# A change to a kernel

A Trainium2 kernel in raw Bass. Each change is traced through the code before it is run; then its result is given, and at the end why.

## The inputs

From the reference program:

~~~python
D_MODEL = 1024
BATCH = 1
SEQ = 512
DEPTH = 1
DEC_BATCH = 1
DEC_SEQ = 64
PAST_LEN = 512
CHUNK = 64
HEAD_DIM = 64
SWA_HEADS = 8
SWA_KV_HEADS = 2
SWA_GROUP = SWA_HEADS // SWA_KV_HEADS
WINDOW = 128
WINDOW_CHUNKS = WINDOW // CHUNK
SB_HEADS = 8
SB_BLOCK = 128
N_BUCKETS = 32
MAX_DISTANCE = 128
D_FF = 4 * D_MODEL
EPS = 1e-6
NEG_INF = -1e30
SWA_Q = SWA_HEADS * HEAD_DIM
SWA_KV = SWA_KV_HEADS * HEAD_DIM
SB_W = SB_HEADS * HEAD_DIM
D_IN = SWA_Q + 2 * SWA_KV + 3 * SB_W + 2 * D_MODEL
SPLITS = (SWA_Q, SWA_Q + SWA_KV, SWA_Q + 2 * SWA_KV, SWA_Q + 2 * SWA_KV + SB_W,
          SWA_Q + 2 * SWA_KV + 2 * SB_W, SWA_Q + 2 * SWA_KV + 3 * SB_W)
kernel_name = "streaming_swa_sink_stickbreak_hybrid_step"
_drawn_inputs = setup_inputs
def setup_inputs(seed: int = 0) -> dict:
    key = jax.random.key(seed)
    ks = jax.random.split(key, 20)
    f = jnp.float32
    def nrm(k, shape, scale):
        return jax.random.normal(k, shape, f) * scale
    swa_cache = min(WINDOW, PAST_LEN)
    return {
        "x_prompt": nrm(ks[0], (BATCH, SEQ, D_MODEL), 1.0),
        "x_sample": nrm(ks[1], (DEC_BATCH, DEC_SEQ, D_MODEL), 1.0),
        "cache_swa_k": nrm(ks[2], (DEPTH, DEC_BATCH, swa_cache, SWA_KV_HEADS, HEAD_DIM), 1.0),
        "cache_swa_v": nrm(ks[3], (DEPTH, DEC_BATCH, swa_cache, SWA_KV_HEADS, HEAD_DIM), 1.0),
        "cache_sb_k": nrm(ks[4], (DEPTH, DEC_BATCH, PAST_LEN, SB_HEADS, HEAD_DIM), 1.0),
        "cache_sb_v": nrm(ks[5], (DEPTH, DEC_BATCH, PAST_LEN, SB_HEADS, HEAD_DIM), 1.0),
        "rel_bias_table": nrm(ks[6], (N_BUCKETS, SWA_HEADS), 0.1),
        "g_norm1": 1.0 + nrm(ks[7], (DEPTH, D_MODEL), 0.05),
        "w_in": nrm(ks[8], (DEPTH, D_MODEL, D_IN), D_MODEL ** -0.5),
        "swa_sinks": nrm(ks[9], (DEPTH, SWA_HEADS), 0.5),
        "w_proj_a": nrm(ks[10], (DEPTH, SWA_Q, D_MODEL), SWA_Q ** -0.5),
        "w_proj_b": nrm(ks[11], (DEPTH, SB_W, D_MODEL), SB_W ** -0.5),
        "w_out": nrm(ks[12], (DEPTH, D_MODEL, D_MODEL), D_MODEL ** -0.5),
        "g_norm2": 1.0 + nrm(ks[13], (DEPTH, D_MODEL), 0.05),
        "w_up": nrm(ks[14], (DEPTH, D_MODEL, D_FF), D_MODEL ** -0.5),
        "w_down": nrm(ks[15], (DEPTH, D_FF, D_MODEL), D_FF ** -0.5),
        "g_final": 1.0 + nrm(ks[16], (D_MODEL,), 0.05),
    }
def setup_inputs(seed=0):
    import zlib
    import numpy as np
    out = dict(_drawn_inputs(seed))
    spreads = {}
    factors = {'cache_sb_k': 2.857, 'rel_bias_table': 8.0, 'swa_sinks': 8.0}
    for name, (base, spread) in spreads.items():
        noise = np.random.default_rng([zlib.crc32(name.encode()), seed]).standard_normal(out[name].shape)
        drawn = base * np.exp(spread * noise) if base else spread * noise
        out[name] = __import__('jax').numpy.asarray(drawn.astype(out[name].dtype))
    for name, factor in factors.items():
        out[name] = (out[name] * factor).astype(out[name].dtype)
    return out
~~~

## The kernel

This version passes the check below. Parts that the changes do not touch are left out, as marked.

~~~python
from contextlib import ExitStack
import numpy as np
import concourse.bass as bass
from concourse import mybir
F32 = mybir.dt.float32
F32R = mybir.dt.float32r
BF16 = mybir.dt.bfloat16
I32 = mybir.dt.int32
ALU = mybir.AluOpType
ACT = mybir.ActivationFunctionType
P = 128
D = 1024
KT = D // P
SEQ, NEW = 512, 64
TOK = SEQ + NEW
HALF = TOK // 2
TT = SEQ // P
PAST, WIN, CH = 512, 128, 64
HD, SBH, SWH, KVH = 64, 8, 8, 2
# ... lines 20 to 25 left out
QA, KA, VA, QB, KB, VB = 0, 4, 5, 6, 10, 14
# ... lines 27 to 31 left out
def width(t):
    return P if t < TT else NEW
def build(nc, x_prompt, x_sample, cache_swa_k, cache_swa_v, cache_sb_k, cache_sb_v, rel_table, g1, w_in, sinks,
          w_pa, w_pb, w_out, g2, w_up, w_down, gf, consts, onehot, y_prompt, y_sample, p_swa_k, p_swa_v,
          p_sb_k, p_sb_v, s_swa_k, s_swa_v, s_sb_k, s_sb_v):
    with ExitStack() as ctx:
        def sem(name):
            return ctx.enter_context(nc.semaphore(name))
# ... lines 40 to 48 left out
        w_hi = keep("w_hi", [P, 4, KT, P], F32R)
        w_lo = keep("w_lo", [P, 4, KT, P], F32R)
        raw = keep("raw", [P, 2, KT, 2 * P])
        a_hi = keep("a_hi", [P, KT, TOK], F32R)
        a_lo = keep("a_lo", [P, KT, TOK], F32R)
        xoff = top[0]
        xT = keep("xT", [P, KT, TOK])
        rms = keep("rms", [P, TOK])
        ident = keep("ident", [P, P])
# ... lines 58 to 60 left out
        mask2 = keep("mask2", [P, 2 * P], BF16)
        smask = keep("smask", [P, 4 * NEW], BF16)
        gcol = keep("gcol", [P, 2 * KT])
# ... lines 64 to 66 left out
        ss = keep("ss", [P, 8])
# ... lines 68 to 75 left out
        def work(name, shape, off, dt=F32):
            return at(name, shape, dt, wk + off)
        qkvT = work("qkvT", [P, QKV, TOK], 0)
        sp_hi = work("sp_hi", [P, SBW], 32256, F32R)
        sp_lo = work("sp_lo", [P, SBW], 37888, F32R)
        oa_hi = work("oa_hi", [P, 4, TOK], 43520, F32R)
        oa_lo = work("oa_lo", [P, 4, TOK], 43520 + 9216, F32R)
        gate = work("gate", [P, KT, TOK], 43520)
        m_a = work("m_a", [P, KT, TOK], 61952)
        ob_hi = work("ob_hi", [P, 4, TOK], 80384, F32R)
        ob_lo = work("ob_lo", [P, 4, TOK], 80384 + 9216, F32R)
# ... lines 87 to 94 left out
        qa_st = at("qa_st", [P, 2, 4, TOK], F32R, xoff)
# ... lines 96 to 103 left out
        va_st = work("va_st", [P, 6, KVH, 2, HD], 91648, F32R)
        vaR = work("vaR", [P, 3, P], 97792)
        kaR = work("kaR", [P, 2, P], 99328)
        ckaR = work("ckaR", [P, P], 100352)
        frow = work("frow", [SWH, RELS], 94976)
        oneh = work("oneh", [NB, RELS], 97024)
# ... lines 110 to 115 stand in the diff
        mg = work("mg", [P, 2, 2, TOK], 0)
        h_hi = work("h_hi", [P, KT, TOK], 0, F32R)
        h_lo = work("h_lo", [P, KT, TOK], 18432, F32R)
        sq_sum = work("sq_sum", [P, TOK], 36864)
        sq = work("sq", [P, 2, TOK], 39168)
        up_t = work("up_t", [P, 2, TOK], 43776)
        up_f = work("up_f", [P, 2, TOK], 48384)
        x_out = work("x_out", [P, TT + 1, D], 52992)
        gf_b = work("gf_b", [P, D], 73472)
        rrep2 = work("rrep2", [P, TT + 1, P], 77568)
        pan = ctx.enter_context(nc.psum_tensor("pan", [P, 2, 2, 512], F32))
        att = ctx.enter_context(nc.psum_tensor("att", [P, 4, 512], F32))
        x_spill = nc.dram_tensor("x_spill", [P, KT, TOK], F32, kind="Internal").ap()
        rel_rows = nc.dram_tensor("rel_rows", [SWH, RELS], F32, kind="Internal").ap()
        toep = nc.dram_tensor("toep", [P, SWH, RELS], F32, kind="Internal").ap()
        raw_in = [sem("raw_in0"), sem("raw_in1")]
# ... lines 132 to 138 stand in the diff
        xT_out, xT_ready, h_hi_ready, h_ready = sem("xT_out"), sem("xT_ready"), sem("h_hi_ready"), sem("h_ready")
        ss_ready, ss_out, mean_ready, root_ready, rtok_ready = sem("ss_ready"), sem("ss_out"), sem("mean_ready"), sem("root_ready"), sem("rtok_ready")
        rrep_ready, rms_out, rms_ready = sem("rrep_ready"), sem("rms_out"), sem("rms_ready")
        spilled = sem("spilled")
        frow_out, frow_ready, rows_out, toep_out, bias_in = sem("frow_out"), sem("frow_ready"), sem("rows_out"), sem("toep_out"), sem("bias_in")
        ca_in = sem("ca_in")
        va_out, va_hi = sem("va_out"), sem("va_hi")
        sw_staged, sc_out, max_ready = sem("sw_staged"), sem("sc_out"), sem("max_ready")
        negm_ready, snk_ready, exp_ready, den_ready, rden_ready = sem("negm_ready"), sem("snk_ready"), sem("exp_ready"), sem("den_ready"), sem("rden_ready")
        qa_hi_ready, ka_hi_ready, pT_split = sem("qa_hi_ready"), sem("ka_hi_ready"), sem("pT_split")
        p_ready, pT_out, pT_ready, swo_out, swo_hi, swo_taken = sem("p_ready"), sem("pT_out"), sem("pT_ready"), sem("swo_out"), sem("swo_hi"), sem("swo_taken")
        krows_out, vrows_out, vrows_ready, krows_ready = sem("krows_out"), sem("vrows_out"), sem("vrows_ready"), sem("krows_ready")
        csb_in, ckT_out, ckT_ready = sem("csb_in"), sem("ckT_out"), sem("ckT_ready")
        z_out, nabs_ready, e_ready, l_ready = sem("z_out"), sem("nabs_ready"), sem("e_ready"), sem("l_ready")
        sp_ready, sp_hi_ready, sp_split, tail_out, a_ready = sem("sp_ready"), sem("sp_hi_ready"), sem("sp_split"), sem("tail_out"), sem("a_ready")
        sbo_out, sbo_hi, sbo_taken = sem("sbo_out"), sem("sbo_hi"), sem("sbo_taken")
        kq_hi_ready, kq_ready, v_hi_ready, v_ready = sem("kq_hi_ready"), sem("kq_ready"), sem("v_hi_ready"), sem("v_ready")
        sp_added = sem("sp_added")
        a_hi_ready, a_split, ob_low, obt_ready = sem("a_hi_ready"), sem("a_split"), sem("ob_low"), sem("obt_ready")
        gate_ready, ma_gated = sem("gate_ready"), sem("ma_gated")
        mf_ready, m_hi_ready, m_ready = sem("mf_ready"), sem("m_hi_ready"), sem("m_ready")
        x_back = sem("x_back")
        sq_ready, sq_added, h2_hi_ready, h2_ready = sem("sq_ready"), sem("sq_added"), sem("h2_hi_ready"), sem("h2_ready")
        uf_ready, u_hi_ready, u_ready = sem("uf_ready"), sem("u_hi_ready"), sem("u_ready")
        xo_out, xo_ready, gf_in, y_ready_v, y_ready_a = sem("xo_out"), sem("xo_ready"), sem("gf_in"), sem("y_ready_v"), sem("y_ready_a")
        zero_ready, newton = sem("zero_ready"), sem("newton")
        stored = sem("stored")
        def sw_cols(t):
            return slice(0, WIN + NEW) if t == TT else slice(P, 2 * P) if t == 0 else slice(0, 2 * P)
# ... lines 168 to 170 left out
            return att[0:kn, 2, kb * 256:kb * 256 + 256].rearrange("p (e n) -> p e n", e=2)[:, :, 0:NEW]
        def proj_tile(n):
            return 4 * (n // 4) + 2 * (n % 2) + (n // 2) % 2
        def halves(ap):
            return ap.rearrange("p (h t) -> p h t", h=2)
        def pan_out(buf):
# ... lines 177 to 182 stand in the diff
            return (j + 2) % 4
        BANK = {"A": 0, "B": 512, "C": 1024}
        PROMPT_W = {"A": 512, "B": 512, "C": 384}
        SAMPLE_W = {"A": 512, "B": 512, "C": 256}
        PROMPT_KB = {0: (0, 0, 0, 512), 1: (2, 1024, 128, 384), 2: (1, 512, 256, 256), 3: (1, 768, 256, 256)}
        SAMPLE_KB = {0: (0, 0), 1: (0, 256), 2: (1, 512), 3: (1, 768), 4: (2, 1024)}
# ... lines 189 to 192 left out
        V_BANKS = (att[:, 3], pan[:, 1, 0], pan[:, 1, 1], att[:, 3], att[:, 3])
# ... lines 194 to 200 left out
        def _(sp_):
            def load(slot, d, view, free):
                if free is not None:
                    sp_.wait_ge(w_lo_ready, free)
                for h in range(2):
                    sp_.dma_start(raw[:, slot, 4 * h:4 * h + 4, :], view(h)).then_inc(raw_in[slot], 16)
            def wide(w, c):
                v = w.rearrange("(k p) n -> p k n", p=P)
                return lambda h: v[:, 4 * h:4 * h + 4, bass.ts(c, 256)]
# ... lines 210 to 232 stand in the diff
            sp_.dma_start(vaR[:, 1, :], cache_swa_v).then_inc(ca_in, 16)
            sp_.wait_ge(rows_out, 16)
# ... lines 235 to 241 stand in the diff
                load(0, None, wide(w_in, i * 2 + 4), i * 4 + 6)
            load(1, 9, proj(w_pa, 0), 16)
            load(0, 10, proj(w_pa, 1), 18)
            sp_.wait_ge(sw_staged, 1)
            for rows, prompt, sample in ((kaR[:, 0, :], p_swa_k, None), (vaR[:, 0, :], p_swa_v, None)):
                sp_.dma_start(prompt, rows).then_inc(stored, 16)
# ... lines 248 to 270 left out
            sp_.dma_start(xT[:], x_spill).then_inc(x_back, 16)
# ... lines 272 to 274 left out
            sp_.dma_start(gf_b[:], gf.unsqueeze(0).to_broadcast([P, D])).then_inc(gf_in, 16)
# ... lines 276 to 290 left out
        def _(pool):
            def split(slot, rs, j, ready):
                pool.wait_ge(w_hi_ready, ready)
                nc.gpsimd.tensor_tensor(w_lo[:, slot, :, :], raw[:, rs, :, j * P:(j + 1) * P],
                                        w_hi[:, slot, :, :].bitcast(F32), ALU.subtract).then_inc(w_lo_ready, 1)
# ... lines 296 to 300 left out
            def stage_low(i, q, done, count):
                pool.wait_ge(done, count)
                pool.wait_ge(kq_hi_ready, i * 2 + (q + 1))
                own, other = slice(q * HD, (q + 1) * HD), slice((1 - q) * HD, (2 - q) * HD)
                nc.gpsimd.tensor_tensor(q_lo[q][own], qkvT[own, i + QB, 0:SEQ], q_hi[q][own].bitcast(F32), ALU.subtract)
                nc.gpsimd.tensor_tensor(k_st[q][other], qkvT[own, i + KB, 0:SEQ], k_st[q][own].bitcast(F32), ALU.subtract)
                nc.gpsimd.tensor_tensor(q_lo[q][other], qkvT[own, i + QB, 0:SEQ], q_hi[q][own].bitcast(F32), ALU.subtract).then_inc(kq_ready, 1)
# ... lines 308 to 311 left out
            stage_low(0, 0, w_lo_ready, first_panel(5) + 3)
            split_body(5, (3,))
            stage_low(0, 1, w_lo_ready, first_panel(5) + 4)
            for q in range(2):
                split_body(6, (2 * q, 2 * q + 1))
                stage_low(1, q, w_lo_ready, first_panel(6) + 2 * q + 2)
            with pool.Fori(7, 9) as b:
                for j in range(4):
                    split_body(b, (j,))
                    pool.wait_ge(gate_ready, (b - 7) * 4 + j + 1)
                    nc.gpsimd.tensor_tensor(m_a[:, (b - 7) * 4 + j, :], m_a[:, (b - 7) * 4 + j, :],
                                            gate[:, (b - 7) * 4 + j, :], ALU.mult).then_inc(ma_gated, 1)
# ... lines 324 to 329 left out
        def _(act):
            def round_w(panel, j, loads):
                act.wait_ge(raw_in[1 - j // 2], loads * 32)
                act.wait_ge(tile_out, 2 * panel - 6)
                nc.scalar.activation(w_hi[:, slot4(j), :, :], raw[:, 1 - j // 2, :, (j % 2) * P:(j % 2 + 1) * P],
                                     ACT.Copy).then_inc(w_hi_ready, 1)
            def round_at(n):
                act.wait_ge(raw_in[n // 2 % 2], (n // 4 + 1) * 32)
                act.wait_ge(tile_out, 2 * n - 6)
                nc.scalar.activation(w_hi[:, n % 4, :, :], raw[:, n // 2 % 2, :, (n % 2) * P:(n % 2 + 1) * P], ACT.Copy).then_inc(w_hi_ready, 1)
# ... lines 340 to 369 stand in the diff
            act.wait_ge(frow_out, 1)
            nc.scalar.activation(frow[:], pan[0:SWH, 1, 0, 0:RELS], ACT.Copy).then_inc(frow_ready, 1)
            act.wait_ge(raw_in[1], 32)
            for j in range(2):
                nc.scalar.activation(w_hi[:, 2 + j, :, :], raw[:, 1, :, j * P:(j + 1) * P], ACT.Copy).then_inc(w_hi_ready, 1)
            for n in range(4, 11):
                round_at(n)
                if n == 5:
                    act.wait_ge(spilled, 16)
                    act.wait_ge(tile_taken, 2 * KA)
                    for e in range(2):
                        own = slice(e * HD, (e + 1) * HD)
                        nc.scalar.activation(qa_st[own, e], qkvT[own, QA:QA + 4, :], ACT.Copy).then_inc(qa_hi_ready, 1)
                if n == 8:
                    act.wait_ge(tile_taken, 2 * KA + 2)
                    for e in range(KVH):
                        own = slice(e * HD, (e + 1) * HD)
                        for half in (slice(0, HD), slice(HD, P)):
                            nc.scalar.activation(ka_hi[half, e, 0:SEQ], qkvT[own, KA, 0:SEQ], ACT.Copy)
                            last = nc.scalar.activation(ka_hi[half, e, SEQ + WIN:], qkvT[own, KA, SEQ:TOK], ACT.Copy)
                    last.then_inc(ka_hi_ready, 1)
            def exps(g):
                t, r = SW_ORDER[g % 5], g % 2
                w, ks = width(t), sw_cols(t)
                act.wait_ge(snk_ready, g + 1)
                for e in range(2):
                    nc.scalar.activation(s_sw[0:w, r, e, ks], s_sw[0:w, r, e, ks], ACT.Exp, bias=negm[0:w, r, e:e + 1],
                                         accum_out=den[0:w, r, e:e + 1])
                nc.scalar.activation(snk[0:w, r, :], snk[0:w, r, :], ACT.Exp).then_inc(exp_ready, 1)
            def normalise(g):
                t, r = SW_ORDER[g % 5], g % 2
                w, ks = width(t), sw_cols(t)
                act.wait_ge(rden_ready, g + 1)
                for e in range(2):
                    last = nc.scalar.activation(s_sw[0:w, r, e, ks], s_sw[0:w, r, e, ks], ACT.Copy, scale=rden[0:w, r, e:e + 1])
                last.then_inc(p_ready, 1)
            def take_pT(g):
                t, r = SW_ORDER[g % 5], g % 2
                act.wait_ge(pT_out, g + 1)
                if t == TT:
                    for kb, kn in ((0, P), (1, NEW)):
                        last = nc.scalar.activation(pT_hi[0:kn, r, 2 * kb:2 * kb + 2, 0:NEW], sample_pT(kb, kn), ACT.Copy)
# ... lines 412 to 433 left out
            for j in range(4):
                act.wait_ge(ckT_out, j + 1)
                nc.scalar.activation(cKT[:, j, :], att[:, 2 + j % 2, :], ACT.Copy).then_inc(ckT_ready, 1)
            round_at(21)
            def take_v_rows(n):
                t = V_ORDER[n]
                act.wait_ge(vrows_out, n + 1)
                nc.scalar.activation(vR[0:width(t), t, :], V_BANKS[n][0:width(t), :], ACT.Copy).then_inc(vrows_ready, 1)
# ... lines 442 to 469 left out
            def stage_high(i, q):
# ... lines 471 to 473 left out
                nc.scalar.activation(q_hi[q][other], qkvT[own, i + QB, 0:SEQ], ACT.Copy).then_inc(kq_hi_ready, 1)
            for u in range(2):
# ... lines 476 to 487 left out
                nc.scalar.activation(ob_hi[u * HD:(u + 1) * HD, :, SEQ:TOK], att[0:HD, 3, 0:4 * NEW].rearrange("p (h n) -> p h n", h=4),
                                     ACT.Copy).then_inc(sbo_hi, 1)
# ... lines 490 to 495 left out
            def sb_pair(i, with_gates=True, stage=True):
                for q in range(2):
# ... lines 498 to 512 left out
                    nc.scalar.activation(ob_hi[own, i, 0:SEQ], att[0:HD, 3, :], ACT.Copy).then_inc(sbo_hi, 1)
                    nc.scalar.activation(ob_lo[own, i, 0:SEQ], att[HD:P, 3, :], ACT.Copy).then_inc(ob_low, 1)
# ... lines 515 to 519 left out
            for n in range(KT):
                act.wait_ge(mf_ready, n + 1)
                nc.scalar.activation(a_hi[:, proj_tile(n), :], mg[:, n % 2, 1, :], ACT.Copy).then_inc(m_hi_ready, 1)
                if n % 2:
                    round_next(9, n // 2)
            for n in range(KT):
                act.wait_ge(tile_taken, 2 * (first_panel(10) + n) + 2)
                nc.scalar.activation(h_hi[:, n, :], xT[:, n, :], ACT.Copy, scale=gcol[:, KT + n:KT + n + 1]).then_inc(h2_hi_ready, 1)
                act.wait_ge(sq_added, n + 1)
                nc.scalar.activation(sq[:, n % 2, :], xT[:, n, :], ACT.Square).then_inc(sq_ready, 1)
                round_next(10 + n // 4, n % 4)
            def root(n):
                act.wait_ge(mean_ready, n)
                nc.scalar.activation(rtok[:, 0:TT + 1], ss[:, 0:TT + 1], ACT.Sqrt).then_inc(root_ready, 1)
            def up_body(c, i, norm=False):
                for j in range(4):
# ... lines 536 to 539 left out
                    nc.scalar.activation(a_hi[:, i * 4 + j, :], up_f[:, j % 2, :], ACT.Copy).then_inc(u_hi_ready, 1)
# ... lines 541 to 550 left out
            for n in range(KT):
                if n < 4:
                    round_next(26, n)
                act.wait_ge(tile_taken, 2 * (first_panel(26) + n) + 2)
                if n >= 2:
                    act.wait_ge(sq_added, 10 + n)
                nc.scalar.activation(sq[:, n % 2, :], xT[:, n, :], ACT.Square).then_inc(sq_ready, 1)
            root(3)
            act.wait_ge(rtok_ready, 3)
            for t in (1, 3):
# ... lines 561 to 566 stand in the diff
                nc.vector.memset(qscale[:, first:last_], value)
            def constants():
                dve.wait_ge(ident_in, 16)
                dve.wait_ge(const_in, 4 * 16)
                nc.vector.tensor_copy(suffix[:], cst[:, 0:P])
                nc.vector.tensor_scalar(prefix[:], cst[:, 0:P], -1.0, -1.0, ALU.mult, ALU.add)
                nc.vector.tensor_copy(ident_b[:], ident[:])
                nc.vector.memset(mask2[:, 0:P], NEG)
                nc.vector.tensor_copy(mask2[:, P:2 * P], cst[:, P:2 * P])
# ... lines 576 to 596 stand in the diff
                nc.vector.reciprocal(rtok[:, cols], rtok[:, cols]).then_inc(newton, 1)
                dve.wait_ge(newton, 3 * n - 2)
                nc.vector.scalar_tensor_tensor(out=corr[:, cols], in0=rtok[:, cols], scalar=-0.5, in1=rtok[:, cols],
                                               op0=ALU.mult, op1=ALU.mult).then_inc(newton, 1)
                dve.wait_ge(newton, 3 * n - 1)
                nc.vector.tensor_tensor(corr[:, cols], corr[:, cols], ss[:, cols], ALU.mult).then_inc(newton, 1)
                dve.wait_ge(newton, 3 * n)
                nc.vector.scalar_tensor_tensor(out=rtok[:, cols], in0=corr[:, cols], scalar=1.5, in1=rtok[:, cols],
                                               op0=ALU.add, op1=ALU.mult).then_inc(rtok_ready, 1)
                dve.wait_ge(rtok_ready, n)
                if spread:
                    out = (rrep, rrep2)[n - 1]
                    nc.vector.tensor_copy(out[:], rtok[:, 0:TT + 1].unsqueeze(2).to_broadcast([P, TT + 1, P])).then_inc(rrep_ready, 1)
# ... lines 610 to 616 stand in the diff
            dve.wait_ge(consts_ready, 1)
            def take_qkv(panel, tile, buf):
                dve.wait_ge(tile_out, 2 * panel + 2)
                nc.vector.scalar_tensor_tensor(out=halves(qkvT[:, tile, :]), in0=pan_out(buf), scalar=qscale_of(tile),
                                               in1=halves(rms[:]), op0=ALU.mult, op1=ALU.mult).then_inc(tile_taken, 2)
            def qscale_of(tile):
                return qscale[:, bass.ds(tile, 1)] if not isinstance(tile, int) else qscale[:, tile:tile + 1]
            for n in range(4):
                take_qkv(n, n, n % 2)
            def qa_low(e):
                own, other = slice(e * HD, (e + 1) * HD), slice((1 - e) * HD, (2 - e) * HD)
                dve.wait_ge(qa_hi_ready, e + 1)
                return nc.vector.tensor_tensor(qa_st[other, e], qkvT[own, QA:QA + 4, :], qa_st[own, e].bitcast(F32), ALU.subtract)
# ... lines 630 to 637 left out
            for n in range(KVH):
                own = slice(n * HD, (n + 1) * HD)
                for half in (slice(0, HD), slice(HD, P)):
                    nc.vector.tensor_tensor(ka_lo[half, n, 0:SEQ], qkvT[own, KA, 0:SEQ], ka_hi[own, n, 0:SEQ].bitcast(F32), ALU.subtract)
                    nc.vector.tensor_tensor(ka_lo[half, n, SEQ + WIN:], qkvT[own, KA, SEQ:TOK], ka_hi[own, n, SEQ + WIN:].bitcast(F32), ALU.subtract)
# ... lines 643 to 646 left out
            for n in range(KVH):
                for half in (slice(0, HD), slice(HD, P)):
# ... lines 649 to 655 left out
            for n in range(KVH):
                own = slice(n * HD, (n + 1) * HD)
# ... lines 658 to 669 left out
            def scores(g):
# ... lines 671 to 673 left out
                for e in range(2):
                    last = nc.vector.tensor_tensor_reduce(
                        out=s_sw[0:w, r, e, ks], in0=att[0:w, r, e * 256 + c0:e * 256 + c0 + ks.stop - ks.start],
                        in1=bias[0:w, 2 * pair + e, ks], scale=1.0, scalar=NEG, op0=ALU.add, op1=ALU.max,
                        accum_out=mx[0:w, r, e:e + 1])
# ... lines 679 to 681 left out
                nc.vector.scalar_tensor_tensor(out=negm[0:w, r, :], in0=mx[0:w, r, :], scalar=-1.0, in1=ns,
                                               op0=ALU.mult, op1=ALU.min).then_inc(negm_ready, 1)
                dve.wait_ge(negm_ready, g + 1)
                nc.vector.tensor_tensor(snk[0:w, r, :], negm[0:w, r, :], ns, ALU.subtract).then_inc(snk_ready, 1)
            def denominators(g):
                r, w = g % 2, width(SW_ORDER[g % 5])
                dve.wait_ge(exp_ready, g + 1)
                nc.vector.tensor_tensor(den[0:w, r, :], den[0:w, r, :], snk[0:w, r, :], ALU.add).then_inc(den_ready, 1)
# ... lines 690 to 703 left out
            def outputs(g):
# ... lines 705 to 711 left out
                for e in range(2):
                    cols = oa_hi[e * HD:(e + 1) * HD, pair, c0:c0 + w]
# ... lines 714 to 782 left out
            for part in range(2):
                with dve.Fori(2 * part, 2 * part + 2) as i:
                    if part:
                        dve.wait_ge(ma_gated, i * 4 - 4)
                    for q in range(2):
                        u = i * 2 + (2 + q)
                        w = i * 2 + q
                        def take_gate(j):
                            dve.wait_ge(tile_out, 2 * (first_panel(i + 5) + j) + 2)
                            nc.vector.tensor_tensor(halves(gate[:, (i - 2 * part) * 4 + j, :]), pan_out(j % 2), halves(rms[:]), ALU.mult).then_inc(tile_taken, 2)
# ... lines 793 to 795 left out
                        else:
# ... lines 797 to 799 left out
                            nc.vector.tensor_tensor(v_st[:, :, :, 1, :], v, v_st[:, :, :, 0, :].bitcast(F32), ALU.subtract).then_inc(v_ready, 1)
                        for n, bank in enumerate(PROMPT_ORDER):
                            cs = slice(BANK[bank], BANK[bank] + PROMPT_W[bank])
                            dve.wait_ge(a_hi_ready, w * 3 + (n + 1))
                            nc.vector.tensor_tensor(sp_lo[:, cs], sp[:, cs], sp_hi[:, cs].bitcast(F32), ALU.subtract).then_inc(a_split, 1)
# ... lines 805 to 809 left out
                        nc.vector.tensor_tensor(sp[own, 0:SEQ], att[0:HD, 3, :], ob_hi[own, i, 0:SEQ].bitcast(F32), ALU.subtract).then_inc(obt_ready, 1)
                        dve.wait_ge(obt_ready, w + 1)
                        dve.wait_ge(ob_low, w + 1)
                        nc.vector.tensor_tensor(ob_lo[own, i, 0:SEQ], sp[own, 0:SEQ], ob_lo[own, i, 0:SEQ].bitcast(F32), ALU.add).then_inc(sbo_taken, 1)
                        dve.wait_ge(sbo_taken, u + 1)
            def m_low(n):
                dve.wait_ge(m_hi_ready, n + 1)
                nc.vector.tensor_tensor(a_lo[:, proj_tile(n), :], mg[:, n % 2, 1, :], a_hi[:, proj_tile(n), :].bitcast(F32),
                                        ALU.subtract).then_inc(m_ready, 1)
            dve.wait_ge(ma_gated, KT)
            dve.wait_ge(gate_ready, 2 * KT)
            for n in range(KT):
                dve.wait_ge(tile_out, 2 * first_panel(9) + n + 1)
                nc.vector.tensor_tensor(halves(mg[:, n % 2, 0, :]), pan_out(n % 2), halves(gate[:, proj_tile(n), :]), ALU.mult).then_inc(tile_taken, 1)
                dve.wait_ge(tile_taken, 2 * first_panel(9) + n + 1)
                nc.vector.tensor_tensor(mg[:, n % 2, 1, :], mg[:, n % 2, 0, :], m_a[:, proj_tile(n), :], ALU.add).then_inc(mf_ready, 1)
# ... lines 826 to 830 left out
            for n in range(KT):
                dve.wait_ge(tile_out, 2 * (first_panel(10) + n) + 2)
                nc.vector.tensor_tensor(halves(xT[:, n, :]), pan_out(n % 2), halves(xT[:, n, :]), ALU.add).then_inc(tile_taken, 2)
                dve.wait_ge(h2_hi_ready, n + 1)
                nc.vector.scalar_tensor_tensor(out=h_lo[:, n, :], in0=xT[:, n, :], scalar=gcol[:, KT + n:KT + n + 1],
                                               in1=h_hi[:, n, :].bitcast(F32), op0=ALU.mult, op1=ALU.subtract).then_inc(h2_ready, 1)
                dve.wait_ge(sq_ready, n + 1)
                dve.wait_ge(sq_added, n + 2)
                nc.vector.tensor_tensor(sq_sum[:], sq_sum[:], sq[:, n % 2, :], ALU.add).then_inc(sq_added, 1)
            def mean(n):
                dve.wait_ge(ss_out, n)
                nc.vector.tensor_scalar(ss[:, 0:TT], att[:, 0, 0:TT], 1.0 / D, EPS, ALU.mult, ALU.add)
                nc.vector.tensor_scalar(ss[0:NEW, TT:TT + 1], att[0:NEW, 0, TT:TT + 1], 1.0 / D, EPS, ALU.mult, ALU.add).then_inc(mean_ready, 1)
            mean(1)
            token_rms(2)
            def up_body(c, i):
                for j in range(4):
                    dve.wait_ge(tile_out, 2 * (first_panel(c * 4 + i + 12) + j) + 2)
                    nc.vector.tensor_tensor(halves(up_t[:, j % 2, :]), pan_out(j % 2), halves(rms[:]), ALU.mult).then_inc(tile_taken, 2)
                    dve.wait_ge(tile_taken, 2 * (first_panel(c * 4 + i + 12) + j) + 2)
                    nc.vector.scalar_tensor_tensor(out=up_f[:, j % 2, :], in0=up_t[:, j % 2, :], scalar=0.0, in1=up_t[:, j % 2, :],
                                                   op0=ALU.max, op1=ALU.mult).then_inc(uf_ready, 1)
                    dve.wait_ge(u_hi_ready, c * 8 + i * 4 + (j + 1))
                    nc.vector.tensor_tensor(a_lo[:, i * 4 + j, :], up_f[:, j % 2, :], a_hi[:, i * 4 + j, :].bitcast(F32),
                                            ALU.subtract).then_inc(u_ready, 1)
            for i in range(2):
                up_body(0, i)
            with dve.Fori(0, 3) as c:
                with dve.Fori(0, 2) as i:
                    for j in range(4):
                        dve.wait_ge(tile_out, 2 * (first_panel(c * 4 + i + 14) + j) + 2)
                        nc.vector.tensor_tensor(halves(xT[:, i * 4 + j, :]), pan_out(j % 2), halves(xT[:, i * 4 + j, :]), ALU.add).then_inc(tile_taken, 2)
# ... lines 863 to 866 left out
            def take_rows(n):
# ... lines 868 to 872 left out
                nc.vector.tensor_tensor(x_out[0:NEW, TT, n * P:(n + 1) * P], att[0:NEW, b0 + 1, 0:P], gn[0:NEW, :], ALU.mult).then_inc(xo_ready, 1)
            for n in range(KT):
                dve.wait_ge(tile_out, 2 * (first_panel(26) + n) + 2)
                nc.vector.tensor_tensor(halves(xT[:, n, :]), pan_out(n % 2), halves(xT[:, n, :]), ALU.add).then_inc(tile_taken, 2)
                dve.wait_ge(sq_ready, KT + n + 1)
                dve.wait_ge(sq_added, 11 + n)
                nc.vector.tensor_tensor(sq_sum[:], sq_sum[:], sq[:, n % 2, :], ALU.add).then_inc(sq_added, 1)
# ... lines 880 to 885 left out
            for t in (0, 2, 4):
                w = width(t)
                nc.vector.tensor_scalar(x_out[0:w, t, :], x_out[0:w, t, :], rtok[0:w, t:t + 1], None, ALU.mult).then_inc(y_ready_v, 1)
        @block.tensor
        def _(pe):
            def mm3(out, wh, wl, xh, xl, first, last):
                for n, (w, x) in enumerate(((wh, xh), (wh, xl), (wl, xh))):
                    for h in range(2):
                        got = nc.tensor.matmul(out[:, h, 0:HALF], w, x[:, h * HALF:(h + 1) * HALF],
                                               start=first and n == 0, stop=last and n == 2)
                return got
            def panel(number, slot, buf, hi, lo, ks=range(KT), part=(0, KT), ready=None, taken=True):
                if part[0] == 0:
                    pe.wait_ge(w_lo_ready, number + 1)
                    if taken:
                        pe.wait_ge(tile_taken, 2 * number - 2)
                for n in range(*part):
                    k = ks[n]
                    if ready:
                        pe.wait_ge(ready[0], ready[1] + n + 1)
                    got = mm3(pan[:, buf, :, :], w_hi[:, slot, k, :], w_lo[:, slot, k, :], hi[:, k, :], lo[:, k, :], n == 0, n == KT - 1)
                if part[1] == KT:
                    got.then_inc(tile_out, 2)
            def half_panel(number, c2, slot, hi, lo, last=None, middle=None):
                if c2 == 0:
                    pe.wait_ge(w_lo_ready, number + 1)
                pe.wait_ge(tile_taken, 2 * number - 1 + c2)
                for k in range(4):
                    if middle and k == 2:
                        middle()
                    if last and k == 3:
# ... lines 917 to 952 stand in the diff
            pe.wait_ge(tile_taken, 12)
            pe.wait_ge(rms_ready, 1)
            pe.wait_ge(ca_in, 32)
            for t in range(TT):
                nc.tensor.transpose(att[:, 0, t * P:(t + 1) * P], qkvT[:, VA, t * P:(t + 1) * P], ident[:])
            nc.tensor.transpose(att[0:NEW, 1, 0:P], qkvT[:, VA, SEQ:TOK], ident[:])
            nc.tensor.transpose(att[:, 1, P:2 * P], qkvT[:, KA, SEQ - P:SEQ], ident[:])
            nc.tensor.transpose(att[0:NEW, 1, 2 * P:3 * P], qkvT[:, KA, SEQ:TOK], ident[:])
            nc.tensor.transpose(att[:, 1, 3 * P:4 * P], ckaR[:], ident[:]).then_inc(va_out, 1)
            panel(6, 2, 0, a_hi, a_lo, part=(2, KT))
            def scores(g):
# ... lines 964 to 967 left out
                for e in range(2):
                    for part in (ka_hi, ka_lo):
                        got = nc.tensor.matmul(att[0:width(t), r, e * 256:(e + 1) * 256], qa_st[:, e, pair, t * P:t * P + width(t)],
                                               part[:, pair // 2, k0:k0 + 256], start=part is ka_hi, stop=part is ka_lo)
                got.then_inc(sc_out, 1)
            def key_blocks(t):
                return [(0, TT, P), (1, TT + 1, NEW)] if t == TT else [(1, 0, P)] if t == 0 else [(0, t - 1, P), (1, t, P)]
            def transpose_p(g):
                t, r = SW_ORDER[g % 5], g % 2
                w = width(t)
# ... lines 978 to 980 left out
                for kb, _, kn in key_blocks(t):
                    for e in range(2):
                        c = (2 * kb + e) * P
                        got = nc.tensor.transpose(att[0:kn, 2, c:c + w], s_sw[0:w, r, e, kb * P:kb * P + kn], ident[0:w, 0:w])
                got.then_inc(pT_out, 1)
            def values(g):
# ... lines 987 to 991 left out
                for m, (kb, vt, kn, v_part, p_part) in enumerate(terms):
                    got = nc.tensor.matmul(att[0:HD, 3, 0:256].rearrange("p (e n) -> p e n", e=2)[:, :, 0:width(t)],
                                           va_st[0:kn, vt, g // 10, v_part, :], p_part[0:kn, r, 2 * kb:2 * kb + 2, 0:width(t)],
                                           start=m == 0, stop=m == len(terms) - 1)
                got.then_inc(swo_out, 1)
# ... lines 997 to 1011 left out
            def rows(first, t, bank, count):
                n = width(t)
                for f in range(4):
                    got = nc.tensor.transpose(bank[0:n, f * P:(f + 1) * P], qkvT[:, first + f, t * P:t * P + n], ident[:])
                got.then_inc(count, 1)
# ... lines 1017 to 1023 left out
            def cache_k(j):
# ... lines 1025 to 1028 left out
                for k in range(4):
                    got = nc.tensor.transpose(att[:, 2 + j % 2, k * P:(k + 1) * P], ckR[:, k, j * P:(j + 1) * P], ident[:])
                got.then_inc(ckT_out, 1)
# ... lines 1032 to 1042 left out
            def sample_scores(u):
                rows = slice(u * HD, (u + 1) * HD)
                acc(att[:, 2, 0:4 * NEW], ident_b[:], smask[:], start=True)
                for h in range(4):
                    got = acc(att[0:NEW, 2, h * NEW:(h + 1) * NEW], qkvT[rows, KB + h, SEQ:TOK], qkvT[rows, QB + h, SEQ:TOK], stop=h == 3)
                got.then_inc(z_out, 1)
                for kbs in ((2, 3), (0, 1)):
                    for kb in kbs:
                        bank, c = SAMPLE_KB[kb]
                        for h in range(4):
                            got = acc(att[:, bank, c % 512 + h * NEW:c % 512 + (h + 1) * NEW], cKT[rows, h, kb * P:(kb + 1) * P],
                                      qkvT[rows, QB + h, SEQ:TOK], start=kb % 2 == 0 and h == 0, stop=kb % 2 == 1 and h == 3)
                    got.then_inc(z_out, 1)
            def tails(u, order, banks, before_last=None):
                for n, bank in enumerate(order):
# ... lines 1058 to 1060 left out
                    for out, terms in banks[bank]:
                        for m, (matrix, lo, c, w) in enumerate(terms):
                            for part in (sp_hi, sp_lo):
                                got = acc(out[:, lo:lo + w], matrix[:], part[:, c:c + w], stop=m == len(terms) - 1 and part is sp_lo)
                    got.then_inc(tail_out, 1)
# ... lines 1066 to 1076 left out
            for u in range(2):
# ... lines 1078 to 1104 left out
                for h in range(4):
                    c = (2 * h + u) * HD
                    for kb in range(5):
                        v = vR[:, TT, c:c + HD] if kb == 4 else cV[:, kb, c:c + HD]
                        k0 = SAMPLE_KB[kb][1] + h * NEW
                        got = nc.tensor.matmul(att[0:HD, 3, h * NEW:(h + 1) * NEW], v, sp[:, k0:k0 + NEW], start=kb == 0, stop=kb == 4)
# ... lines 1111 to 1125 left out
            with pe.Fori(0, 4) as i:
                for q in range(2):
# ... lines 1128 to 1139 left out
                    for n, kbs in enumerate(((2, 3), (1,), (0,))):
                        pe.wait_ge(a_split, i * 6 + (3 * q + n + 1))
                        for kb in kbs:
                            _, c, q0, w = PROMPT_KB[kb]
                            v = v_st[:, kb, q].rearrange("p a n -> p (a n)")
                            acc(att[:, 3, q0:SEQ], v, sp_hi[:, c:c + w], start=kb == 2)
                            got = acc(att[:, 3, q0:SEQ], v, sp_lo[:, c:c + w], stop=kb == 0)
# ... lines 1147 to 1155 left out
            def feature_sums(n):
                for t in range(TT + 1):
                    w = width(t)
                    got = nc.tensor.matmul(att[0:w, 0, t:t + 1], sq_sum[:, t * P:t * P + w], ones1[:], start=True, stop=True)
# ... lines 1160 to 1175 left out
            def x_rows_out(n):
# ... lines 1177 to 1179 left out
                for t in range(TT + 1):
                    w, b0 = width(t), 2 * (n % 2)
                    out = att[:, b0, t * P:(t + 1) * P] if t < TT else att[0:NEW, b0 + 1, 0:P]
                    got = nc.tensor.transpose(out, xT[:, n, t * P:t * P + w], ident[:])
# ... lines 1184 to 1228 left out
~~~

## The check

Each version is built for the chip and then run in the instruction-level simulator with its race detector on. The run must end, and the outputs must be finite and agree with the reference within bounds. A version can fail by a data race, a semaphore race, a deadlock, NaN or inf, wrong values, a read of memory that it has not written, or a refusal by the build. The simulator fills memory that was never written with NaN and refuses most reads of bytes that still belong to an earlier tile.

## Change 1, to the kernel above

~~~diff
--- before.py
+++ after.py
@@ -110,6 +110,7 @@
         table = work("table", [NB, SWH], 99072)
         x_rows = work("x_rows", [P, TT + 1, D], 61952)
         junk = work("junk", [P, D], 82432)
+        junk_v = work("junk_v", [P, D], 32256)
         rrep = work("rrep", [P, TT + 1, P], 86528)
         cst = work("cst", [P, 320], 89088)
         grow = work("grow", [2 * KT, P], 99200)
@@ -132,7 +133,8 @@
         w_hi_ready, w_lo_ready = sem("w_hi_ready"), sem("w_lo_ready")
         tile_out = sem("tile_out")
         tile_taken = sem("tile_taken")
-        x_in, xs_in = [sem("x_in0"), sem("x_in1")], sem("xs_in")
+        x_in, xs_in = [sem("x_in%d" % q) for q in range(4)], sem("xs_in")
+        warm_ready, xa_ready, ss_v = sem("warm_ready"), sem("xa_ready"), sem("ss_v")
         ident_in, grow_in, const_in = sem("ident_in"), sem("grow_in"), sem("const_in")
         consts_ready = sem("consts_ready")
         gcol_out, gcol_ready = sem("gcol_out"), sem("gcol_ready")
@@ -177,6 +179,9 @@
             return pan[:, buf, :, 0:HALF]
         def att_wide(pair):
             return att[:, 2 * pair:2 * pair + 2, :].rearrange("p b n -> p (b n)")[:, 0:TOK]
+        def x_bank(k):
+            return pan[:, 1].rearrange("p b n -> p (b n)")[:, 0:TOK] if k % 3 == 2 else att_wide(k % 3)
+        ACT_X = (1, 4, 6)
         def first_panel(b):
             return b * 4 + 2
         def slot4(j):
@@ -210,23 +215,22 @@
             def proj(w, c):
                 v = w.rearrange("(k p) n -> p k n", p=P)
                 return lambda h: v[:, :, c * 512 + 256 * h:c * 512 + 256 * h + 256]
-            for part in range(2):
-                cols = slice(part * D // 2, (part + 1) * D // 2)
+            for part in range(4):
+                cols = slice(part * D // 4, (part + 1) * D // 4)
                 sp_.dma_start(x_rows[:, 0:TT, cols], x_prompt.rearrange("(t p) d -> p t d", p=P)[:, :, cols]).then_inc(x_in[part], 16)
                 if part == 0:
-                    sp_.dma_start(grow[0:KT, :], g1.rearrange("(k p) -> k p", p=P)).then_inc(grow_in, 16)
-                    sp_.dma_start(grow[KT:2 * KT, :], g2.rearrange("(k p) -> k p", p=P)).then_inc(grow_in, 16)
                     sp_.dma_start(x_rows[0:NEW, TT, :], x_sample).then_inc(xs_in, 16)
             load(0, 0, wide(w_in, 0), None)
             sp_.dma_start(nsink[:], sinks.unsqueeze(0).to_broadcast([P, SWH])).then_inc(const_in, 16)
             sp_.dma_start(table[:], rel_table).then_inc(const_in, 16)
             sp_.dma_start(oneh[:], onehot).then_inc(const_in, 16)
             sp_.dma_start(cst[:], consts[:, P:]).then_inc(const_in, 16)
-            sp_.wait_ge(x_in[1], 16)
+            sp_.wait_ge(x_in[3], 16)
             load(1, 1, wide(w_in, 1), None)
             load(0, 2, wide(w_in, 2), 2)
             sp_.dma_start(ckaR[:], cache_swa_k).then_inc(ca_in, 16)
-            sp_.wait_ge(xT_ready, KT)
+            sp_.wait_ge(xT_ready, KT - len(ACT_X))
+            sp_.wait_ge(xa_ready, len(ACT_X))
             sp_.dma_start(x_spill, xT[:]).then_inc(spilled, 16)
             sp_.wait_ge(frow_ready, 1)
             sp_.dma_start(rel_rows, frow[:]).then_inc(rows_out, 16)
@@ -235,7 +239,8 @@
             sp_.dma_start(toep, rel_rows.unsqueeze(0).to_broadcast([P, SWH, RELS])).then_inc(toep_out, 16)
             sp_.wait_ge(toep_out, 16)
             sp_.wait_ge(h_ready, KT)
-            sp_.wait_ge(ss_ready, TT + 1)
+            sp_.wait_ge(ss_ready, 3)
+            sp_.wait_ge(ss_v, 2)
             sp_.dma_start(bias[:], bass.AP(toep.tensor, P - 1, [[SWH * RELS - 1, P], [RELS, SWH], [1, 2 * P]])).then_inc(bias_in, 16)
             with sp_.Fori(0, 3) as i:
                 load(1, None, wide(w_in, i * 2 + 3), i * 4 + 4)
@@ -340,30 +345,26 @@
             def round_next(b, j):
                 round_w(first_panel(b) + 4 + j, j, b + 2 + (j // 2))
             act.dma_start(ident[:], consts[:, 0:P]).then_inc(ident_in, 16)
+            act.dma_start(grow[0:KT, :], g1.rearrange("(k p) -> k p", p=P)).then_inc(grow_in, 16)
+            act.dma_start(grow[KT:2 * KT, :], g2.rearrange("(k p) -> k p", p=P)).then_inc(grow_in, 16)
             act.preload_act_table(ACT.Sqrt)
             act.wait_ge(zero_ready, 1)
             act.wait_ge(gcol_ready, 1)
-            def squares(n, t):
-                w = width(t)
-                if t == TT:
-                    act.wait_ge(xs_in, 16)
-                elif t == 0:
-                    act.wait_ge(x_in[0], 16)
-                    act.wait_ge(x_in[1], 16)
-                if n:
-                    act.wait_ge(ss_ready, n)
-                nc.scalar.activation(junk[0:w, :], x_rows[0:w, t, :], ACT.Square, accum_out=ss[0:w, t:t + 1]).then_inc(ss_ready, 1)
+            def squares(t):
+                if t:
+                    act.wait_ge(ss_ready, t)
+                nc.scalar.activation(junk[:], x_rows[:, t, :], ACT.Square, accum_out=ss[:, t:t + 1]).then_inc(ss_ready, 1)
             for k in range(KT):
-                act.wait_ge(xT_ready, k + 1)
-                nc.scalar.activation(a_hi[:, k, :], xT[:, k, :], ACT.Copy, scale=gcol[:, k:k + 1]).then_inc(h_hi_ready, 1)
-                if k in (1, 4, 6, 7):
-                    n = (1, 4, 6, 7).index(k)
-                    squares(n, (TT, 0, 1, 2)[n])
-                if k in (3, 5):
+                act.wait_ge(xT_out, k + 1)
+                nc.scalar.activation(a_hi[:, k, :], x_bank(k), ACT.Copy, scale=gcol[:, k:k + 1]).then_inc(h_hi_ready, 1)
+                if k in ACT_X:
+                    nc.scalar.activation(xT[:, k, :], x_bank(k), ACT.Copy).then_inc(xa_ready, 1)
+                if k >= 6:
                     act.wait_ge(raw_in[0], 32)
-                    j = (k - 3) // 2
+                    j = k - 6
                     nc.scalar.activation(w_hi[:, j, :, :], raw[:, 0, :, j * P:(j + 1) * P], ACT.Copy).then_inc(w_hi_ready, 1)
-            squares(4, 3)
+            for t in range(3):
+                squares(t)
             act.wait_ge(mean_ready, 1)
             nc.scalar.activation(rtok[:, 0:TT + 1], ss[:, 0:TT + 1], ACT.Sqrt).then_inc(root_ready, 1)
             act.preload_act_table_set("natural_log_exp_and_others")
@@ -561,6 +562,7 @@
                 nc.scalar.activation(x_out[:, t, :], x_out[:, t, :], ACT.Copy, scale=rtok[:, t:t + 1]).then_inc(y_ready_a, 1)
         @block.vector
         def _(dve):
+            nc.vector.memset(mask2[:], 0.0).then_inc(warm_ready, 1)
             nc.vector.memset(ss[:], 1.0).then_inc(zero_ready, 1)
             nc.vector.memset(ones1[:], 1.0)
             for first, last_, value in ((0, 4, SCALE), (4, 6, 1.0), (6, 10, SCALE), (10, QKV, 1.0)):
@@ -576,21 +578,26 @@
                 for h in range(4):
                     nc.vector.tensor_copy(smask[:, h * NEW:(h + 1) * NEW], cst[:, 2 * P:2 * P + NEW])
                 nc.vector.tensor_scalar(nsink[:], nsink[:], -1.0, None, ALU.mult).then_inc(consts_ready, 1)
-            def h_low(k):
-                dve.wait_ge(h_hi_ready, k + 1)
-                dve.wait_ge(xT_ready, k + 1)
-                nc.vector.scalar_tensor_tensor(out=a_lo[:, k, :], in0=xT[:, k, :], scalar=gcol[:, k:k + 1],
-                                               in1=a_hi[:, k, :].bitcast(F32), op0=ALU.mult, op1=ALU.subtract).then_inc(h_ready, 1)
             for k in range(KT):
                 dve.wait_ge(xT_out, k + 1)
-                nc.vector.tensor_copy(xT[:, k, :], att_wide(k % 2)).then_inc(xT_ready, 1)
+                if k not in ACT_X:
+                    nc.vector.tensor_copy(xT[:, k, :], x_bank(k)).then_inc(xT_ready, 1)
                 if k == 0:
                     dve.wait_ge(gcol_out, 1)
-                    nc.vector.tensor_copy(gcol[:], pan[:, 1, 1, 0:2 * KT]).then_inc(gcol_ready, 1)
+                    nc.vector.tensor_copy(gcol[:], pan[:, 0, 1, 0:2 * KT]).then_inc(gcol_ready, 1)
                     dve.wait_ge(gcol_ready, 1)
-                if k:
-                    h_low(k - 1)
-            h_low(KT - 1)
+                dve.wait_ge(h_hi_ready, k + 1)
+                nc.vector.scalar_tensor_tensor(out=a_lo[:, k, :], in0=x_bank(k), scalar=gcol[:, k:k + 1],
+                                               in1=a_hi[:, k, :].bitcast(F32), op0=ALU.mult, op1=ALU.subtract).then_inc(h_ready, 1)
+            def squares(n, t):
+                w = width(t)
+                dve.wait_ge(zero_ready, 1)
+                if n:
+                    dve.wait_ge(ss_v, n)
+                nc.vector.tensor_tensor_reduce(out=junk_v[0:w, :], in0=x_rows[0:w, t, :], in1=x_rows[0:w, t, :], scale=1.0, scalar=0.0,
+                                               op0=ALU.mult, op1=ALU.add, accum_out=ss[0:w, t:t + 1]).then_inc(ss_v, 1)
+            squares(0, TT)
+            squares(1, 3)
             def token_rms(n, spread=True):
                 cols = slice(0, TT + 1)
                 dve.wait_ge(root_ready, n)
@@ -610,7 +617,8 @@
                     dve.wait_ge(rms_out, n)
                     nc.vector.tensor_copy(rms[:], att_wide(0)).then_inc(rms_ready, 1)
                     dve.wait_ge(rms_ready, n)
-            dve.wait_ge(ss_ready, TT + 1)
+            dve.wait_ge(ss_ready, 3)
+            dve.wait_ge(ss_v, 2)
             nc.vector.tensor_scalar(ss[:, 0:TT + 1], ss[:, 0:TT + 1], 1.0 / D, EPS, ALU.mult, ALU.add).then_inc(mean_ready, 1)
             token_rms(1)
             constants()
@@ -917,36 +925,53 @@
                         pe.wait_ge(*last)
                     got = mm3(pan[:, c2, :, :], w_hi[:, slot, 4 * c2 + k, :], w_lo[:, slot, 4 * c2 + k, :], hi[:, k, :], lo[:, k, :], k == 0, k == 3)
                 got.then_inc(tile_out, 1)
+            def warm(count):
+                for _ in range(count):
+                    nc.tensor.matmul(pan[:, 0, 0, 0:2 * P], mask2[:, 0:P], mask2[:], start=True, stop=True)
+            pe.wait_ge(warm_ready, 1)
+            warm(20)
             pe.wait_ge(ident_in, 16)
             for k in range(KT):
-                if k % 4 == 0:
-                    pe.wait_ge(x_in[k // 4], 16)
-                if k >= 2:
-                    pe.wait_ge(xT_ready, k - 1)
+                pe.wait_ge(x_in[k // 2], 16)
+                if k == 0:
+                    pe.wait_ge(xs_in, 16)
+                if k >= 3:
+                    pe.wait_ge(h_ready, k - 2)
+                    if k - 3 in ACT_X:
+                        pe.wait_ge(xa_ready, ACT_X.index(k - 3) + 1)
                 for t in range(TT + 1):
                     n = width(t)
-                    if k == 0 and t == TT:
-                        pe.wait_ge(xs_in, 16)
-                    got = nc.tensor.transpose(att_wide(k % 2)[:, t * P:t * P + n], x_rows[0:n, t, k * P:(k + 1) * P], ident[0:n, 0:n])
+                    got = nc.tensor.transpose(x_bank(k)[:, t * P:t * P + n], x_rows[0:n, t, k * P:(k + 1) * P], ident[0:n, 0:n])
                 got.then_inc(xT_out, 1)
-                if k == 1:
+                if k == 0:
                     pe.wait_ge(grow_in, 2 * 16)
-                    nc.tensor.transpose(pan[:, 1, 1, 0:2 * KT], grow[:], ident[0:2 * KT, 0:2 * KT]).then_inc(gcol_out, 1)
+                    nc.tensor.transpose(pan[:, 0, 1, 0:2 * KT], grow[:], ident[0:2 * KT, 0:2 * KT]).then_inc(gcol_out, 1)
+                warm(2)
+            pe.wait_ge(gcol_ready, 1)
+            pe.wait_ge(w_hi_ready, 1)
+            for k in range(KT):
+                pe.wait_ge(h_ready, k + 1)
+                for x in (a_hi, a_lo):
+                    for h in range(2):
+                        nc.tensor.matmul(pan[:, 0, h, 0:HALF], w_hi[:, 0, k, :], x[:, k, h * HALF:(h + 1) * HALF], start=k == 0 and x is a_hi, stop=False)
+            pe.wait_ge(w_lo_ready, 1)
+            for k in range(KT):
+                for h in range(2):
+                    got = nc.tensor.matmul(pan[:, 0, h, 0:HALF], w_lo[:, 0, k, :], a_hi[:, k, h * HALF:(h + 1) * HALF], start=False, stop=k == KT - 1)
+            got.then_inc(tile_out, 2)
             pe.wait_ge(const_in, 4 * 16)
             nc.tensor.matmul(pan[0:SWH, 1, 0, 0:RELS], table[:], oneh[:], start=True, stop=True).then_inc(frow_out, 1)
-            panel(0, 0, 0, a_hi, a_lo, ready=(h_ready, 0), taken=False)
             def spread_rms(n, rep):
                 pe.wait_ge(rrep_ready, n)
                 for t in range(TT + 1):
                     w = width(t)
                     got = nc.tensor.matmul(att_wide(0)[:, t * P:t * P + w], rep[0:w, t, :], ident[0:w, 0:w], start=True, stop=True)
                 got.then_inc(rms_out, 1)
-            pe.wait_ge(xT_ready, KT)
-            pe.wait_ge(h_hi_ready, KT)
+            pe.wait_ge(xa_ready, len(ACT_X))
+            pe.wait_ge(frow_ready, 1)
+            panel(1, 1, 1, a_hi, a_lo, part=(0, 6), taken=False)
             spread_rms(1, rrep)
-            pe.wait_ge(frow_ready, 1)
-            pe.wait_ge(gcol_ready, 1)
-            panel(1, 1, 1, a_hi, a_lo, taken=False)
+            panel(1, 1, 1, a_hi, a_lo, part=(6, KT), taken=False)
             for n in range(2, 6):
                 panel(n, n % 4, n % 2, a_hi, a_lo)
             panel(6, 2, 0, a_hi, a_lo, part=(0, 2))
~~~

### Trace

1. Hunks in order.
- `junk_v` [P, D] fp32 at work offset 32256.
- `x_in` grows to four semaphores; new `warm_ready`, `xa_ready`, `ss_v`.
- `x_bank(k)`: `att` banks 0-1 for k%3=0, `att` banks 2-3 for k%3=1, `pan[:, 1]` for k%3=2; `ACT_X = (1, 4, 6)`.
- SP: x in four column parts; `grow` loads leave; spill waits `xT_ready` 5 and `xa_ready` 3.
- SP: `bias` load waits `ss_ready` 3, `ss_v` 2.
- ACT: loads `grow`; `a_hi` and three `xT` tiles read from `x_bank(k)`; `w_hi` rounds at k=6,7; squares for t=0,1,2; waits on `x_in`, `xs_in` go.
- DVE: `memset(mask2)` increments `warm_ready`.
- DVE: five `xT` copies, `a_lo` from `x_bank(k)`, `gcol` from `pan[:, 0, 1]`, squares for t=4,3.
- DVE: mean waits `ss_ready` 3, `ss_v` 2.
- PE: `warm` matmuls into `pan[:, 0, 0]`, new transpose waits, panel 0 inline, panel 1 split around `spread_rms`.

2. Counts. `xT_ready` increments for k=0,2,3,5,7, five, equal to `KT - len(ACT_X)`. `xa_ready` reaches 3, `ss_ready` 3, `ss_v` 2, `tile_out` +2 for panel 0. Each `x_in[q]` has one DMA, waited at 16; k=7 waits `x_in[3]`, columns 768..1023, covering 896..1023. `grow_in` is waited at 32, both DMAs. The counts agree.

3. Deadlock in the opening? PE: warm, k=0 (`xT_out` 1), grow transpose (`gcol_out`). DVE: copy 0, `gcol` copy, `gcol_ready`. ACT passes `gcol_ready`, writes `a_hi` 0; DVE writes `a_lo` 0. PE k=3 waits `h_ready` 1, k=4 waits `h_ready` 2 and `xa_ready` 1, k=7 waits `h_ready` 5 and `xa_ready` 2. ACT k=6 waits `raw_in[0]` 32, from a load with `free` None. PE waits `w_hi_ready` 1 only after k=7's transposes. No cycle forms among the printed lines.

4. Bank reuse by PE transposes. k=3 overwrites `x_bank(0)`: `h_ready` 1 follows DVE's last read and, through `h_hi_ready` 1, ACT's read. k=4 over k=1 also needs ACT's `xT` copy: `xa_ready` 1. k=7 over k=4: `xa_ready` 2. These waits close the write-after-read.

5. ACT against DVE on one `x_bank(k)`. The Trainium skill's "PSUM — Partial Sum Buffer" states that any two different engines on one bank and quadrant at once collide, ScalarE read against VectorE read included, whatever the columns. Are the two readers kept apart?
- k=0: ACT's `activation(a_hi[:, 0, :], x_bank(0)...)` follows `gcol_ready` 1, incremented by the DVE instruction after the copy of `x_bank(0)`; DVE's `scalar_tensor_tensor` waits `h_hi_ready` 1. Ordered.
- k=1 (in `ACT_X`): ACT runs the `a_hi` activation with `.then_inc(h_hi_ready, 1)` to 2, then `activation(xT[:, 1, :], x_bank(1), ACT.Copy)`. DVE waits `xT_out` 2 and `h_hi_ready` 2, then reads `in0=x_bank(1)`. No `xa_ready` wait stands on DVE. The same increment that releases DVE precedes ACT's second read, so both read `att` banks 2-3, all 128 partitions, with nothing between them.
- k=2: ACT waits only `xT_out` 3 and reads `pan[:, 1]`; DVE waits only `xT_out` 3 and runs `tensor_copy(xT[:, 2, :], x_bank(2))`. ACT never waits `xT_ready`. Unordered.
- k=3,5,7 repeat the k=2 pattern; k=4,6 repeat k=1.
The removed code had ACT read SBUF `xT` after `xT_ready`, so DVE alone read the bank. Seven of eight trips now hold an unordered pair of engines on one PSUM bank; the first is k=1.

6. Warm matmuls and accumulation bits. `warm` writes `pan[:, 0, 0, 0:256]`, a bank no other engine touches then; `gcol` sits in `pan[:, 0, 1]`, a different bank. Panel 0 waits `gcol_ready` 1 before writing `pan[:, 0, 1]`. Its first two matmuls (k=0, `a_hi`, h=0,1) carry `start=True`, one per bank, and the rest accumulate: hi·hi, hi·lo, lo·hi as in `mm3`. Matmuls complete in program order per the PSUM page, so the last `warm` precedes them. Operands: `mask2` bf16, written by the memset behind `warm_ready` 1; output 256 fp32 columns fits a bank.

7. `mask2` rewrite in `constants()` against the warm reads. `constants()` follows `token_rms(1)`, whose `dve.wait_ge(rms_out, n)` is met by a PE matmul after every `warm`. That wait orders it.

8. `frow` matmul into `pan[0:SWH, 1, 0]`, the bank of `x_bank(5)`. PE has waited `h_ready` 8; k=5 is outside `ACT_X`, and ACT's read precedes `h_hi_ready` 6. Panel 1 waits `frow_ready` 1 before writing `pan[:, 1]`. ACT reaches the `frow` copy after `mean_ready` 1 and its Sqrt, none of which needs panel 1. `spread_rms` writes `att_wide(0)` = `x_bank(6)`, behind `xa_ready` 3 and `h_ready` 8. Closed by those waits.

9. Squares without `x_in` waits. ACT's follow `xT_out` 8, which PE gave after waiting all four `x_in` and `xs_in`; DVE's follow the same count. `ss` columns 0-2 come from ACT, 3-4 from DVE, both behind `zero_ready`; rows 64..127 of column 4 keep the memset 1.0. `junk` and `junk_v` rewrites are chained by `ss_ready` and `ss_v`. `accum_out` is fp32.

10. `junk_v` spans 32256..36352. `qkvT` tile 14 starts at 14×2304 = 32256, and `sp_hi` also. DVE itself writes `qkvT` after its waits on `ss_v` 2, and `junk_v` is never read. `QKV` and the first writers of `sp_hi` are in lines left out.

11. Panel 1 split: `part=(0, 6)` waits `w_lo_ready` 2 and starts at n=0; `part=(6, KT)` continues without start and increments `tile_out`. `spread_rms` uses `att` banks, so the bits of `pan[:, 1]` stay. The spill waits both `xT` counters.

12. Weighing. Counts, bank reuse by PE, accumulation flags and new operands close on quoted waits. The one open fault is step 5: ACT and DVE read the same PSUM banks with no semaphore between them, present on every schedule from k=1. The values read would be right in a simulator that ignored read-against-read; the check counts a PSUM bank conflict as a race, so the expected first failure is that conflict on `att` banks 2-3 at k=1.

Verdict before the run: it fails with a data race (chance of passing: 22 in 100).

### Result

The version failed with a data race.

~~~text
PsumBankConflict: PSUM bank conflict (core 0): DVE READ(att) and the earlier Activation READ(att) both use PSUM bank 6, partitions 0-31, and nothing orders them: the earlier instruction is Activation instruction #6 and engine DVE is only synchronized with Activation instructions through #5.
Prior Instruction I-658 : ACT Activation out=[dt.float32@xT_54_set+576:[[4608, 128], [1, 576]]] in=[dt.float32@att_set+1024:[[2048, 128], [1, 576]], 0, 1, 0] func=ActivationFunctionType.Copy  update:S[xa_ready]++1
Current Instruction I-1788 : DVE TensorScalarPtr wait:S[h_hi_ready]>=2 out=[dt.float32r@a_lo_53_set+576:[[4608, 128], [1, 576]]] in=[dt.float32@att_set+1024:[[2048, 128], [1, 576]], dt.float32@gcol_62_set+1:[[16, 128], [1, 1]], dt.float32@a_hi_52_set+576:[[4608, 128], [1, 576]]] op0=AluOpType.mult reverse0=False op1=AluOpType.subtract reverse1=False apply_transpose=False is_tensor_scalar_addr=False is_scalar_tensor_tensor=True is_tensor_tensor_scan=False negate_second_output=False  update:S[h_ready]++1
~~~

## Trying a fix

Step 5 found this fault. Activation #6 is the k=1 `xT` copy, I-658; DVE's I-1788 reads bank 6, `att` bank 2, after `h_hi_ready` 2 alone. The repair needs `xa_ready` before DVE's read for `ACT_X`, and `xT_ready` before ACT's read at the other k.

~~~diff
--- before.py
+++ after.py
@@ -357,4 +357,6 @@
             for k in range(KT):
                 act.wait_ge(xT_out, k + 1)
+                if k not in ACT_X:
+                    act.wait_ge(xT_ready, k + 1 - sum(j < k for j in ACT_X))
                 nc.scalar.activation(a_hi[:, k, :], x_bank(k), ACT.Copy, scale=gcol[:, k:k + 1]).then_inc(h_hi_ready, 1)
                 if k in ACT_X:
@@ -588,4 +590,6 @@
                     dve.wait_ge(gcol_ready, 1)
                 dve.wait_ge(h_hi_ready, k + 1)
+                if k in ACT_X:
+                    dve.wait_ge(xa_ready, ACT_X.index(k) + 1)
                 nc.vector.scalar_tensor_tensor(out=a_lo[:, k, :], in0=x_bank(k), scalar=gcol[:, k:k + 1],
                                                in1=a_hi[:, k, :].bitcast(F32), op0=ALU.mult, op1=ALU.subtract).then_inc(h_ready, 1)
~~~

For k=0,2,3,5,7 ACT waits `xT_ready` 1 to 5, so DVE's copy, ACT's read and DVE's `a_lo` read take turns. For k=1,4,6 both ACT reads precede DVE's, behind `xa_ready` 1 to 3. Every wait names an earlier instruction of the same or a previous k, so no cycle forms. The main risk is `junk_v`, whose region may meet a buffer in a left-out line, or a second fault hidden behind this one. Chance of passing: 82 in 100.

The patched version passed the check.

The run confirms that the order of reads per trip satisfies the check (the patched version was not run on a chip). It cures the fault: real waits now separate the two readers. At k=0 the `xT_ready` wait adds nothing to `gcol_ready`. The overlap of ACT's `a_hi` read with DVE's copy at k=2,3,5,7 is given up. The two hunks were not tested apart. The pass also answers the forecast's doubt about `junk_v`, which rested on left-out lines, for the simulator.

## Why change 1 failed

The deciding rule is in the Trainium skill's "PSUM — Partial Sum Buffer": two engines on one bank and quadrant at once collide, read against read included. Before the change DVE alone read the transposed x from PSUM, and ACT worked from the SBUF copy behind `xT_ready`.

A chip would be harmed when the reads overlap: that page reports `PSUM_COLLISION`, status 1004 and mostly wrong read data (not run for this kernel).

The trace in hindsight. Step 5 decided it, and the run bore it out at the trip it named. Its second pattern, k=2,3,5,7, was not reached in the failing run; the patched version orders it too. Step 10 rested on left-out lines (`QKV`, the first writers of `sp_hi`); the patched version leaves `junk_v` where it was and passes, which settles that overlap for the simulator.

To carry over. When a change lets a second engine access a PSUM bank, list every TensorE, ScalarE and VectorE access of that bank per loop trip, by 32-partition quadrant. Check that of any two accesses by different engines to the same quadrant, the later one waits, directly or through other waits, for an increment on the earlier access or on a later compute instruction or drain of the earlier access's engine. An increment raised before that access, or the shared producer's semaphore alone, does not order them.
